# A change to a kernel

A Trainium2 kernel in Tile. Each change is traced through the code before it is run; then its result is given, and at the end why.

## The inputs

From the reference program:

~~~python
D_MODEL = 1024
BATCH = 1
SEQ = 512
DEPTH = 1
D_BRANCH = 512
N_BRANCHES = 3
EPS = 1e-6
GMLP_CHUNK = 128
GMLP_GROUPS = 4
GMLP_GDIM = D_BRANCH // GMLP_GROUPS
GLA_HEADS = 4
GLA_DK = D_BRANCH // 2 // GLA_HEADS
GLA_DV = D_BRANCH // GLA_HEADS
GLA_GATE_RANK = 16
GLA_GATE_TAU = 16.0
GLA_CHUNK = 64
DSA_HEADS = 4
DSA_HDIM = D_BRANCH // DSA_HEADS
DSA_IDX_HEADS = 4
DSA_IDX_DIM = 64
DSA_QBLOCK = 128
DSA_TOPK_MAX = 256
N_BUCKETS = 32
MAX_DISTANCE = 128
N_GROUPS = 4
EXPERTS_PER_GROUP = 4
N_EXPERTS = N_GROUPS * EXPERTS_PER_GROUP
D_EXPERT = 256
TOPK_IN_GROUP = 2
IN_SIZES = (
    D_BRANCH, D_BRANCH,
    GLA_HEADS * GLA_DK, GLA_HEADS * GLA_DK,
    GLA_HEADS * GLA_DV, GLA_HEADS * GLA_DV,
    GLA_GATE_RANK,
    DSA_HEADS * DSA_HDIM, DSA_HEADS * DSA_HDIM, DSA_HEADS * DSA_HDIM,
    DSA_IDX_HEADS * DSA_IDX_DIM, DSA_IDX_DIM, DSA_IDX_HEADS,
    N_BRANCHES * D_MODEL,
)
N_IN = sum(IN_SIZES)
kernel_name = "hybrid_gmlp_gla_dsa_hier_moe"
~~~

The reference program's inputs, by name, type and shape:

~~~text
x: float32 [1, 512, 1024]
c: float32 [1, 1024]
w_mod: float32 [1, 1024, 6144]
b_mod: float32 [1, 6144]
g_norm1: float32 [1, 1024]
g_norm2: float32 [1, 1024]
w_in: float32 [1, 1024, 7508]
gmlp_ln_g: float32 [1, 512]
gmlp_ln_b: float32 [1, 512]
gmlp_w_s: float32 [1, 4, 128, 128]
gmlp_b_s: float32 [1, 4, 128]
gla_w_gate2: float32 [1, 16, 256]
gla_b_gate: float32 [1, 256]
gla_norm_g: float32 [1, 128]
dsa_qnorm_g: float32 [1, 128]
dsa_knorm_g: float32 [1, 128]
rel_bias: float32 [32, 4]
w_branch: float32 [1, 3, 512, 1024]
b_branch_gate: float32 [1, 3, 1024]
w_out: float32 [1, 1024, 1024]
w_group: float32 [1, 1024, 4]
b_group: float32 [1, 4]
w_router: float32 [1, 1024, 16]
b_router: float32 [1, 16]
w_exp_gate: float32 [1, 16, 1024, 256]
w_exp_up: float32 [1, 16, 1024, 256]
w_exp_down: float32 [1, 16, 256, 1024]
~~~

## The kernel

This version passes the check below. Parts that the changes do not touch are left out, as marked.

~~~python
import math
from contextlib import ExitStack
from types import SimpleNamespace
import numpy as np
import concourse.bass as bass
import concourse.tile as tile
from concourse import mybir
from concourse.bass import ds
from concourse._compat import with_exitstack
FT = mybir.dt.float32
FR = mybir.dt.float32r
I32 = mybir.dt.int32
AF = mybir.ActivationFunctionType
OP = mybir.AluOpType
AX = mybir.AxisListType
PSUM = bass.MemoryType.PSUM
DRAM = bass.MemoryType.DRAM
S = 512
D = 1024
NT = 4
EPS = 1e-6
TOPK = 128
NEG = -1e30
OFF = -3e38
TILES_T = (["sp", "iq0", "iq1"] + [f"gq{i}" for i in range(2)] + [f"gk{i}" for i in range(2)]
           + [f"au{i}" for i in range(4)] + [f"ga{i}" for i in range(24)])
COLS = {"au": 0, "av": 512, "gq": 1024, "gk": 1280, "gv": 1536, "gr": 2048, "lr": 2560, "dq": 2576,
        "dk": 3088, "dv": 3600, "iq": 4112, "ik": 4368, "iw": 4432, "ga": 4436}
TOK = [n + str(i) for n in ("gv", "gr", "av", "dq", "dk", "dv") for i in range(2)]
C_IOTA, C_TOK, C_KC, C_KT, C_KE, C_KO, C_LST = 0, 128, 132, 180, 228, 276, 324
C_END = 452
PRE = 4
HOLD_FROM, HOLD_TO, AHEAD = 26, 96, 5
MODS = (2, 1, 4, 1, 1, 2)
LV = [1, 2, 4, 8, 16, 32, 64]
START = """
# ... lines 37 to 131 left out
def bcast(ap, n, off=0, p=128):
    return bass.AP(tensor=ap.tensor, offset=ap.offset + off, ap=[[0, p], [1, n]])
class Weave:
    def __init__(self):
        self.q, self.t, self.n = [], 0, 0
    def start(self, gen, delay=0):
        self.q.append((self.t + delay, self.n, gen))
        self.n += 1
    def tick(self):
        due = sorted(e for e in self.q if e[0] <= self.t)
        self.q = [e for e in self.q if e[0] > self.t]
        for _, n, g in due:
            d = next(g, None)
            if d is not None:
                self.q.append((self.t + d, n, g))
        self.t += 1
    def drain(self):
        while self.q:
            self.tick()
@with_exitstack
def trunk(ctx: ExitStack, tc: tile.TileContext, I, out, dbg=None):
    nc = tc.nc
    dbg = dbg or {}
    def dump(name, ap):
        if name in dbg:
            nc.sync.dma_start(dbg[name], ap)
    V, A, G, T, SY = nc.vector, nc.scalar, nc.gpsimd, nc.tensor, nc.sync
    consts = ctx.enter_context(tc.tile_pool(name="consts", bufs=1))
    dram = ctx.enter_context(tc.tile_pool(name="dram", bufs=1, space=DRAM))
    pmm = ctx.enter_context(tc.tile_pool(name="pmm", bufs=3, space=PSUM))
    pms = ctx.enter_context(tc.tile_pool(name="pms", bufs=5, space=PSUM))
    sm = ctx.enter_context(tc.tile_pool(name="sm", bufs=2))
    ph1 = ExitStack()
    def pool(name, st=ph1, bufs=1, side="left"):
        return st.enter_context(tc.tile_pool(name=name, bufs=bufs, side=side, reuse_waits="tile"))
# ... lines 167 to 176 left out
    BUFS = {"Y": 2, "YB": 2, "MG": 2, "T1": 1, "T2": 1, "T3": 1, "E": 2}
    def bank(name="ms"):
        return (pmm if name == "mm" else pms).tile([128, 512], FT, name="bank_" + name)
    def sml(name="s"):
        return sp_.tile([128, 512], FT, name=name, tag="s")
    def big(tag, name, dt=FT, n=2048):
        return {"Y": mp, "YB": mp, "T1": bp, "T2": bp}.get(tag, bt_).tile([128, n], dt, name=name, tag=tag, bufs=BUFS[tag])
    def pair(tag, name):
        return [big(tag, name + x, FR).rearrange("p (k t) -> p k t", k=4) for x in "hl"]
    def mm3(o, l, r, first, last, order=((0, 0), (0, 1), (1, 0))):
        for i, (a, b) in enumerate(order):
            T.matmul(o, l[a], r[b], start=first and i == 0, stop=last and i == 2)
    def rsqrt(dst, src, scale, n):
        t = sm.tile([128, n], FT, name="rs_t", tag="rs_t", bufs=3)
        V.tensor_scalar(t, src, scale, EPS, OP.mult, OP.add)
        G.tensor_tensor(dst, t, mhalf[:, 0:n], OP.pow)
    def split(hi, lo, src, eng=None, scale=None):
        if scale is None:
            A.activation(hi, src, AF.Copy)
            (eng or V).tensor_tensor(lo, src, hi.bitcast(FT), OP.subtract)
        else:
            A.activation(hi, src, AF.Copy, scale=scale)
            V.scalar_tensor_tensor(lo, src, scale, hi.bitcast(FT), OP.mult, OP.subtract)
    ident = consts.tile([128, 128], FT, name="ident")
    pv = consts.tile([128, 66], FT, name="pv")
    A.dma_start(pv, I["pv"])
    A.dma_start(ident, I["id"])
    mhalf = consts.tile([128, 16], FT, name="mhalf")
    ones_c = consts.tile([128, 128], FR, name="ones_c")
# ... lines 206 to 212 left out
    def load_mod(dc):
        t = big(("Y", "YB")[dc % 2], "wmod").rearrange("p (k h c) -> p k h c", k=8, h=2)
        a = I["w_mod"]
        for h in range(2):
            SY.dma_start(t[:, :, h, :], bass.AP(tensor=a.tensor, offset=a.offset + dc * 128 + 1024 * h,
                                                ap=[[8 * 6144, 128], [6144, 8], [1, 128]]))
        wmr.append(t)
    def load_unit(src, k):
        raw = ws.tile([128, 1024], FT, name="raw", bufs=3)
        SY.dma_start(raw.rearrange("p (k c) -> p k c", k=k), src)
        return raw
    def split_unit(raw, k, hl=None, eng=None):
        hi, lo = hl or (ws.tile([128, 1024], FR, name="whi"), ws.tile([128, 1024], FR, name="wlo"))
        split(hi, lo, raw, eng)
        return [t.rearrange("p (k c) -> p k c", k=k) for t in (hi, lo)]
    def first_load(i):
        first_raw[i] = load_unit(I["w_t"][i].rearrange("p (k c) -> p k c", k=8), 8)
    mgt = [big("MG", f"mg_{i}", FR) for i in range(2)]
    fu = {}
    def first_hi(i):
        fu[i] = [ws.tile([128, 1024], FR, name="whi"), ws.tile([128, 1024], FR, name="wlo")] if i < 4 else [mgt[j][:, (i - 4) * 1024:(i - 3) * 1024] for j in range(2)]
        A.activation(fu[i][0], first_raw[i], AF.Copy)
    def first_lo(i, eng):
        {"V": V, "G": G}[eng].tensor_tensor(fu[i][1], first_raw[i], fu[i][0].bitcast(FT), OP.subtract)
        fu[i] = [t.rearrange("p (k c) -> p k c", k=8) for t in fu[i]]
    wmm = sml("wmm").bitcast(mybir.dt.bfloat16)[:, 0:512]
    V.memset(wmm, 0.0)
    th = sm.tile([128, 8], FT, name="c_th")
    A.activation(th, pv[:, PV_C:PV_C + 8], AF.Tanh, scale=0.5)
    c_act = consts.tile([128, 8], FT, name="c_act")
    V.scalar_tensor_tensor(th, th, 1.0, pv[:, PV_C:PV_C + 8], OP.add, OP.mult)
    V.tensor_scalar(c_act, th, 0.5, None, OP.mult)
    bsc = consts.tile([128, 8], FT, name="bsc")
    V.tensor_scalar(bsc, pv[:, PV_SC:PV_SC + 8], 1.0, None, OP.add)
    bgh = consts.tile([128, 24], FT, name="bgh")
    V.tensor_scalar(bgh, pv[:, PV_BG:PV_BG + 24], 0.5, None, OP.mult)
    gqk = consts.tile([128, 1], FT, name="gqk")
    V.tensor_tensor(gqk, pv[:, PV_Q:PV_Q + 1], pv[:, PV_K:PV_K + 1], OP.mult)
    hT = [hp.tile([128, 8, 512], FR, name="hTh"), hp.tile([128, 8, 512], FR, name="hTl")]
    xnT = [big("T1", "xnT0").rearrange("p (k t) -> p k t", k=4), big("T2", "xnT1").rearrange("p (k t) -> p k t", k=4)]
    ss = sm.tile([128, 4], FT, name="ss", bufs=1)
    rstd = sm.tile([128, 4], FT, name="rstd1", bufs=1)
    xb_ = {}
    def x_sq(ti):
        A.activation(big("E", "scr", n=1024), xts[ti], AF.Square, accum_out=ss[:, ti:ti + 1])
    def x_rstd(ti):
        rsqrt(rstd[:, ti:ti + 1], ss[:, ti:ti + 1], 1.0 / D, 1)
    def x_norm(ti):
        V.tensor_scalar(xts[ti], xts[ti], rstd[:, ti:ti + 1], None, OP.mult)
    def x_t(ti, dcs=range(7)):
        for dc in dcs:
            if dc not in xb_:
                xb_[dc] = bank("mm" if dc in (1, 2, 4) else "ms")
            T.transpose(xb_[dc][:, ti * 128:(ti + 1) * 128], xts[ti][:, dc * 128:(dc + 1) * 128], ident)
    def x_evac(dc, eng):
        b, xn = xb_.pop(dc), xnT[dc // 4][:, dc % 4]
        if eng == "A":
            A.activation(xn, b, AF.Copy)
        else:
            V.tensor_copy(xn, b)
    md_ = {}
    def mod_products(dc):
        acc = sml("macc").rearrange("p (i h c) -> p i h c", i=2, h=2)
        pg = sml("mpg").rearrange("p (i h c) -> p i h c", i=2, h=2)
        for i in range(2):
            A.activation(pg[:, i], wmr[dc][:, 6 + i], AF.Copy, scale=c_act[:, 6 + i:7 + i])
        md_[dc] = acc, pg
    def mod_sums(dc, ks):
        acc, pg = md_[dc]
        for k in ks:
            V.scalar_tensor_tensor(acc[:, k % 2], wmr[dc][:, k], c_act[:, k:k + 1], pg[:, k] if k < 2 else acc[:, k % 2], OP.mult, OP.add)
        if 5 in ks:
            V.tensor_tensor(acc[:, 0], acc[:, 0], acc[:, 1], OP.add)
    def mod_column(dc):
        md = bank()
        for h in range(2):
            T.matmul(md[:, h:h + 1], md_[dc][0][:, 0, h], ones_c[:, 0:1].bitcast(FT), start=True, stop=True)
        md_[dc] = md
    mc_, hf_ = {}, {}
    def mod_scale(dc):
        md = md_[dc]
        mc = mc_[dc] = sm.tile([128, 2], FT, name="mc", bufs=3)
        V.tensor_scalar(mc[:, 1:2], md[:, 1:2], bsc[:, dc:dc + 1], pv[:, PV_G1 + dc:PV_G1 + dc + 1], OP.add, OP.mult)
        V.tensor_scalar(mc[:, 0:1], md[:, 0:1], pv[:, PV_SH + dc:PV_SH + dc + 1], None, OP.add)
    def h_hi(dc):
        A.activation(hT[0][:, dc], xnT[dc // 4][:, dc % 4], AF.Identity, bias=mc_[dc][:, 0:1], scale=mc_[dc][:, 1:2])
    def h_full(dc):
        hf_[dc] = sml("hf")
        V.tensor_scalar(hf_[dc], xnT[dc // 4][:, dc % 4], mc_[dc][:, 1:2], mc_[dc][:, 0:1], OP.mult, OP.add)
    def h_lo(dc, eng):
        {"V": V, "G": G}[eng].tensor_tensor(hT[1][:, dc], hf_.pop(dc), hT[0][:, dc].bitcast(FT), OP.subtract)
    sb = {}
    nf = [0] * 6
    def first_c(i, dc, q):
        if i not in sb:
            sb[i] = bank("mm" if i < 3 else "ms")
        w = fu[i][q == 1]
        T.matmul(sb[i], w[:, dc] if len(w.shape) == 3 else w[:, dc * 128:dc * 128 + 128], hT[q == 2][:, dc], start=nf[i] == 0, stop=nf[i] == 23)
        nf[i] += 1
    def load_xt(ti):
        SY.dma_start(xts[ti], I["x"][ti * 128:(ti + 1) * 128])
    def warm(n):
        b = bank()
        for _ in range(n):
            T.matmul(b, wmm[:, 0:128], wmm, start=True, stop=True)
    STEPS = {"Lx": load_xt, "Lm": load_mod, "Lu": first_load, "sq": x_sq, "rs": x_rstd, "sc": x_norm, "xt": x_t, "xs": lambda dc: [x_t(ti, (dc,)) for ti in range(NT)], "xe": x_evac,
# ... lines 319 to 327 left out
    TLr = c1.tile([128, 1280], FR, name="TLr")
    mk = c1.tile([128, 768], mybir.dt.uint8, name="mk")
    masks = [mk[:, 128 * i:128 * (i + 1)] for i in range(6)]
    neg0 = c1.tile([128, 128], FT, name="neg0")
    gnb = c1.tile([128, 128], FT, name="gnb")
    relt = sm.tile([32, 4], FT, name="relt", bufs=1)
    K = SimpleNamespace()
    def load_consts():
        K.tl0 = big("E", "tl0")
        SY.dma_start(K.tl0, I["tl"])
        K.wg2 = sml("wg2")[0:32, 0:256]
        G.memset(K.wg2, 0.0)
        SY.dma_start(K.wg2[0:16], I["wg2"])
        SY.dma_start(K.wg2[16:17], I["bg2"])
        K.t5 = sml("t5")
        SY.dma_start(K.t5[0:32, :], I["t5"])
        SY.dma_start(relt, I["rel"])
        SY.dma_start(neg0, I["neg"])
        SY.dma_start(gnb, bcast(I["gnorm"], 128))
    u_d = dram.tile([4, 640], FT, name="u_d")
    m_d = dram.tile([128, 4, 640], FT, name="m_d")
    mod_d = dram.tile([2, 1024], FT, name="mod_d")
    wv = Weave()
    R = SimpleNamespace()
    sc_t = [None]
    bg = []
    def fill(n):
        for _ in range(min(n, len(bg))):
            bg.pop(0)()
# ... lines 357 to 359 left out
    def add_units(lst):
        i0 = len(units)
        units.extend(lst)
        return list(range(i0, len(units)))
# ... lines 364 to 378 left out
    def need(us):
        while us and pos_["split"] <= us[-1]:
            prefetch(us[-1] + 1, us[-1] + 3)
    rounds_per_tick = [0]
    def chunk(us, fn):
        need(us)
        wv.tick()
        fn()
        n, u = 0, us[-1] + 1
        while u < len(units) and n < 2:
            n += units[u][0] == "w"
            u += 1
        prefetch(u, u + 3)
        fill(rounds_per_tick[0])
    def job_t(name, evac, *hl):
        us = add_units([("w", I["w_t"][TILES_T.index(name)].rearrange("p (k c) -> p k c", k=8), 8) + hl])
        def run():
            b = bank("mm" if us[0] else "ms")
            for hf in range(2):
                def go(hf=hf):
                    g = usplit[us[0]]
                    for kt in range(4 * hf, 4 * hf + 4):
                        mm3(b, [x[:, kt] for x in g], [x[:, kt] for x in hT], kt == 0, kt == 7)
                chunk(us, go)
            evac(b)
        jobs.append(run)
    def job_m(name, evac, hl=None):
        i = 2 * TOK.index(name)
        us = add_units([("w", I["w_m"][i + q].rearrange("p (k c) -> p k c", k=4), 4) + ((lambda q=q: hl(q),) if hl else ()) for q in range(2)])
        def run():
            for j in range(2):
                b = bank("mm")
                for t in range(2):
                    def go(t=t):
                        g = [usplit[u] for u in us]
                        ti = 2 * j + t
                        for kt in range(8):
                            mm3(b[:, t * 256:t * 256 + 256], [x[:, kt, ti * 128:(ti + 1) * 128] for x in hT],
                                [x[:, kt % 4] for x in g[kt // 4]], kt == 0, kt == 7)
                    chunk(us, go)
                evac(b.rearrange("p (t c) -> p t c", t=2), j)
        jobs.append(run)
    def job_a(hf, kt, q, fn):
        a = I["w_mod"]
        src = bass.AP(tensor=a.tensor, offset=a.offset + kt * 6144 + 2048 + 2048 * hf + 1024 * q, ap=[[8 * 6144, 128], [1, 1024]])
        add_units([(fn, src.rearrange("p (k c) -> p k c", k=1), 1)])
    def job_f(fn):
        jobs.append(fn)
    def go_all():
        while jobs:
            jobs.pop(0)()
    def indexer():
# ... lines 431 to 434 left out
        ik = [sp_.tile([128, 512], FR, name="ik" + x, tag="s") for x in "hl"]
# ... lines 436 to 456 left out
        iw = c1.tile([128, 16], FT, name="iw")
# ... lines 458 to 460 left out
        for ti in (1, 2, 3):
            wd = 128 * (ti + 1)
            sc = c1.tile([128, wd], FT, name=f"sc{ti}")
# ... lines 464 to 479 left out
            def rnd(sc=sc, r=0):
                m8 = sm.tile([128, 8], FT, name="m8", bufs=4)
                V.max(m8, sc)
                V.match_replace(sc, m8, sc, -3e38)
                if r == TOPK // 8 - 1:
                    V.tensor_scalar(sc, sc, -3e38, NEG, OP.not_equal, OP.mult)
# ... lines 486 to 494 left out
        uz = sm.tile([4, 128], FT, name="uz", bufs=1)
# ... lines 496 to 500 left out
    st = {}
# ... lines 502 to 524 left out
    def gla():
        ghl, gv, sg, yb = st["ghl"], st["gv"], st["sg"], st["yb"]
        P = c1.tile([128, 2, 256], FT, name="P")
        heads = c1.tile([128, 2], FT, name="heads")
# ... lines 529 to 533 left out
        def pairs(AD, E, lv):
            B = LV[lv]
# ... lines 536 to 548 left out
        def diagonal(AD, pr):
            b = bank()
            for ti in range(NT):
                T.matmul(b[:, 2 * ti:2 * ti + 2], pr[:, ti * 128:(ti + 1) * 128], heads, start=True, stop=True)
            for h in range(2):
                V.tensor_tensor(t4(AD[h]), ident[:, None, :].to_broadcast([128, 4, 128]),
                                b[:, h:8:2][:, :, None].to_broadcast([128, 4, 128]), OP.mult)
        def scale_k(E, lv, half):
            halves_ = lambda a: a.rearrange("p (n u b) -> p n u b", u=2, b=(LV + [128, 256])[lv])[:, :, 0]
            G.tensor_tensor(halves_(E), halves_(E), halves_(gqk_t[:, 1, half]), OP.mult)
        def scale_q(E, lv, half):
            B = (LV + [128, 256])[lv]
            odd = lambda a: a.rearrange("p (n u b) -> p n u b", u=2, b=B)[:, :, 1]
            q = gqk_t[:, 0, half]
            if lv > 6:
                V.tensor_tensor(odd(E), odd(E), odd(q), OP.mult)
            else:
                for h in range(2):
                    p_ = slice(64 * h, 64 * h + 64)
                    V.tensor_tensor(P[p_, h].rearrange("p (n b) -> p n b", b=B), odd(E[p_]), odd(q[p_]), OP.mult)
        def decay(E, grp, hc, ti):
            b = bank()
            parts = [(0, 512, grp * 512)]
            if grp and ti % 2:
                parts = [(0, 384, 512), (384, 128, 1024)]
            for o, n, c0 in parts:
                for k in range(2):
                    T.matmul(b[:, o:o + n], ghl[:, k, ti, hc], TLr[:, c0:c0 + n], start=k == 0, stop=k == 1)
            A.activation(E[:, :, ti * 128:(ti + 1) * 128], b.rearrange("p (l t) -> p l t", l=4), AF.Exp)
        def finish(half, AD, AO1, AO2):
            yts = []
            for q in range(2):
# ... lines 581 to 591 left out
                oss = sm.tile([128, 4], FT, name="oss")
# ... lines 593 to 596 left out
                ors = sm.tile([128, 4], FT, name="ors")
# ... lines 598 to 612 left out
        for half in range(2):
            hc = slice(half * 128, half * 128 + 128)
            AD = [c1.tile([128, 512], FT, name=f"AD{q}") for q in range(2)]
            AO1 = [c1.tile([128, 512], FT, name=f"AO1{q}") for q in range(2)]
            AO2 = [c1.tile([128, 256], FT, name=f"AO2{q}") for q in range(2)]
            pr = sml("pr")
            G.tensor_tensor(pr, gqk_t[:, 1, half], gqk_t[:, 0, half], OP.mult)
            for grp in range(2):
                E = big("E", "E").rearrange("p (l t) -> p l t", l=4)
# ... lines 622 to 675 left out
    def gmlp_ln():
# ... lines 677 to 688 left out
        mv = sm.tile([128, 4, 2], FT, name="bmv", bufs=1)
        rv = sm.tile([128, 4], FT, name="lrs", bufs=1)
        for ti in range(NT):
            bs = sm.tile([128, 6], FT, name="bst")
# ... lines 693 to 724 left out
    def ev_gk1(b):
        V.tensor_copy(gqk_t[:, 1, 1], b)
        dump("gqk", gqk_t)
    job_t("gk1", ev_gk1, lambda: (lambda t: (t[:, 0:1024], t[:, 1024:2048]))(big("T3", "gk_hl", FR)))
    def f():
        st["av"] = big("YB", "av").rearrange("p (t c) -> p t c", t=4)
        st["au"] = big("YB", "au").rearrange("p (t c) -> p t c", t=4)
    job_f(f)
    def av_hl(q):
        if q == 0:
            st["av_hl"] = [big("Y", "av_hl", FR) for _ in range(2)]
        return [t[:, 1024 * q:1024 * q + 1024] for t in st["av_hl"]]
    for i in range(2):
        def ev(b, j, i=i):
            A.activation(st["av"][:, 2 * j:2 * j + 2, i * 256:(i + 1) * 256], b, AF.Copy)
# ... lines 740 to 742 left out
        def ev(b, g=g):
            A.activation(st["au"][:, g], b, AF.Copy)
# ... lines 745 to 747 left out
    def f():
        st["gv"] = big("T2", "gv").rearrange("p (t c) -> p t c", t=4)
        st["sg"] = big("T3", "sg").rearrange("p (t c) -> p t c", t=4)
        st["yb"] = pair("YB", "yb")
        V.tensor_scalar(gnb, gnb, 0.5, None, OP.mult)
    for i in range(2):
        def ev(b, j, i=i):
            A.activation(st["gv"][:, 2 * j:2 * j + 2, i * 256:(i + 1) * 256], b, AF.Copy)
# ... lines 756 to 760 left out
        def ev(b, j, i=i):
            t = sml("gth").rearrange("p (t c) -> p t c", t=2)
            A.activation(t, b, AF.Tanh, scale=0.5)
            V.scalar_tensor_tensor(t, t, 1.0, b, OP.add, OP.mult)
            for q in range(2):
                G.tensor_tensor(st["sg"][:, 2 * j:2 * j + 2, i * 256 + q * 128:i * 256 + q * 128 + 128],
                                t[:, :, q * 128:(q + 1) * 128], gnb[:, None, :].to_broadcast([128, 2, 128]), OP.mult)
# ... lines 768 to 775 left out
                def go():
                    g = usplit[us[0]]
                    c = slice(q * 128, q * 128 + 128)
                    for k in range(4):
                        mm3(b, [x[:, k, c] for x in g], [x[:, k] for x in y], k == 0, k == 3)
# ... lines 781 to 794 left out
    def branch(n):
        for i in range(4):
            for q in range(2):
                dt = 2 * i + q
                def ev(b, dt=dt):
                    t = sml("gate")
                    A.activation(t, b, AF.Tanh, scale=0.5, bias=bgh[:, 8 * n + dt:8 * n + dt + 1])
                    st["gate", n, dt] = t
                job_t(f"ga{8 * n + dt}", ev)
                if n == 2:
                    some_mods(MODS[0])
            job_up(n, i)
    def f():
        st["mg"] = [big("MG", "mg").rearrange("p (k t) -> p k t", k=4) for _ in range(2)]
    job_f(f)
    branch(0)
    def f():
        st["qT"] = big("Y", "qT").rearrange("p (h t) -> p h t", h=4)
        st["kT"] = big("Y", "kT").rearrange("p (h t) -> p h t", h=4)
    job_f(f)
    def qk_norm(qr, nm, i, j):
# ... lines 816 to 819 left out
        s4 = sm.tile([128, 4], FT, name="qss")
        r4 = sm.tile([128, 4], FT, name="qrs")
# ... lines 822 to 833 left out
        else:
            A.activation(o, pi, AF.Copy)
    def mod_unit(hf, kt, q):
        def fn(raw):
            if (kt, q) == (0, 0):
                st["acc", hf] = big("E", "acc")
            st["accn", hf] = st.get(("accn", hf), 0) + 1
            acc = st["acc", hf]
            c = slice(1024 * q, 1024 * q + 1024)
            if kt == 0:
                V.tensor_scalar(acc[:, c], raw, c_act[:, 0:1], None, OP.mult)
            else:
                V.scalar_tensor_tensor(acc[:, c], raw, c_act[:, kt:kt + 1], acc[:, c], OP.mult, OP.add)
        return fn
    def mod_rows(hf):
# ... lines 849 to 852 left out
        hl = []
        def halves(j):
            if j > 3:
                return
            c = acc[:, j * 512:j * 512 + 512]
            h = [sp_.tile([128, 512], FR, name="acc" + x, tag="s") for x in "hl"]
            A.activation(h[0], c, AF.Copy)
            G.tensor_tensor(h[1], c, h[0].bitcast(FT), OP.subtract)
            hl.append(h)
# ... lines 862 to 864 left out
        for j in range(4):
# ... lines 866 to 877 left out
            if gain:
                V.scalar_tensor_tensor(o[:, s], bm, 1.0, o[:, s], OP.add, OP.mult)
            if hf == (j < 2):
                A.dma_start(mod_d[1 - hf:2 - hf, 512 * (j % 2):512 * (j % 2) + 512], bm[0:1])
            yield 1
    def router_consts():
# ... lines 884 to 905 left out
        V.tensor_tensor(R.brb, R.brb, b[:, 0:27], OP.add)
    mods = [(hf, kt, q) for hf in (1, 0) for kt in range(8) for q in range(2)]
    def some_mods(n):
        for _ in range(min(n, len(mods))):
            m = mods.pop(0)
            job_a(*m, mod_unit(*m))
    for nm in ("dq", "dk"):
        for i in range(2):
            def ev(b, j, i=i, nm=nm):
                qr = sml("qr")
                A.activation(qr, b.rearrange("p t c -> p (t c)"), AF.Copy)
                wv.start(qk_norm(qr, nm, i, j), 1)
            job_m(f"{nm}{i}", ev)
            if (nm, i) == ("dk", 0):
                def f():
                    while not st.get("gla_done"):
                        wv.tick()
                    st["dv"] = big("T3", "dv").rearrange("p (t c) -> p t c", t=4)
                job_f(f)
            if (nm, i) == ("dk", 1):
                some_mods(MODS[1])
    for i in range(2):
        def ev(b, j, i=i):
            A.activation(st["dv"][:, 2 * j:2 * j + 2, i * 256:(i + 1) * 256], b, AF.Copy)
        job_m(f"dv{i}", ev)
        some_mods(MODS[2])
    def attend(h, ti):
# ... lines 933 to 943 left out
        L = sml("L")
        V.scalar_tensor_tensor(L[:, 0:wd], b[:, 0:wd], 128 ** -0.5, bt[:, 384 - 128 * ti:512], OP.mult, OP.add)
        mx, nm, z, rz = [sm.tile([128, 1], FT, name=n, bufs=3) for n in ("mx", "nmx", "z", "rz")]
# ... lines 947 to 956 left out
        pT = sml("pT")
        A.activation(pT[:, 0:wd], pt[:, 0:wd], AF.Copy)
        yield 1
        yb_ = st["yc_b", h]
# ... lines 961 to 963 left out
        if ti == 3:
            yc = st["yc"]
            split(yc[0][:, h], yc[1][:, h], yb_)
            if h == 3:
                st["att_done"] = True
                dump("ych", yc[0].bitcast(FT))
                dump("ycl", yc[1].bitcast(FT))
    def f():
        fill(len(bg))
        st["yc"] = [big(t, "yc", FR).rearrange("p (k t) -> p k t", k=4) for t in ("T1", "T2")]
        n = 0
        for h in range(4):
            for ti in range(NT):
                wv.start(attend(h, ti), n + (2 if ti == 0 else 3))
                n += 1
# ... lines 979 to 982 left out
            def ev(b, dt=dt):
                t = sml("gate")
                A.activation(t, b, AF.Tanh, scale=0.5, bias=bgh[:, 8 + dt:8 + dt + 1])
                st["gate", 1, dt] = t
            job_t(f"ga{8 + dt}", ev)
            some_mods(MODS[3])
        job_up(1, i)
        some_mods(MODS[4])
    RAWS = ["E"] + ["X"] * 5 + ["MG", "MG", "T1", "T2"]
    NRAW = 2 * len(RAWS) + 2
    raws, ids = {}, {}
    wset = lambda e: e if e <= EX else e - 1
    EX, GL = 6, 13
    def expert_src(e, i):
        nm, k = (("w_eg", 8), ("w_eu", 8), ("w_ed", 2))[i]
        src = I[nm][e] if isinstance(e, int) else I[nm][ds(e, 1)].rearrange("e k f -> (e k) f")
        return src.rearrange("(p k) f -> p (k f)", k=k)
    SEQ = []
    for e in range(16):
        SEQ += [(e, 0), (e, 1)] + ([(e - 1, 4), (e - 1, 5)] if e else []) + [(e, 2), (e, 3)]
    SEQ += [(15, 4), (15, 5)]
    AT = {x: j for j, x in enumerate(SEQ)}
    held = []
    def load_raw(j, hold=False, eng=SY):
        if j >= 96:
            return
        if hold:
            held.append(j)
            return
        e, i = SEQ[j]
        if e >= PRE:
            if e not in ids:
                v = R.ex_i if e == EX else R.perm[:, e - PRE:e - PRE + 1]
                ids[e] = nc.sync.value_load(v[0:1], min_val=0, max_val=15)
            e = ids[e]
        if j >= NRAW:
            raws[j] = raws[j - NRAW]
        elif j >= 2 * len(RAWS):
            raws[j] = R.ep.tile([128, 1024], FT, name="raw_p")
        elif j % 2:
            raws[j] = raws[j - 1, 1]
        else:
            t = R.rawx.tile([128, 2048], FT, name="raw_x") if RAWS[j // 2] == "X" else big(RAWS[j // 2], "raw_e")
            raws[j], raws[j, 1] = t[:, 0:1024], t[:, 1024:2048]
        hf = i // 2 if i < 4 else i - 4
        if eng is SY and HOLD_FROM <= j < HOLD_TO:
            SY.value_load(raws[j - AHEAD][0:1, 0:1].bitcast(I32))
        eng.dma_start(raws[j], expert_src(e, i % 2 if i < 4 else 2)[:, hf * 1024:hf * 1024 + 1024])
    def load_x():
        st["x1"] = [big(t, "x1").rearrange("p (t c) -> p t c", t=2) for t in ("T1", "T2")]
        for j in range(2):
            SY.dma_start(st["x1"][j], I["x"][256 * j:256 * j + 256].rearrange("(t p) d -> p t d", p=128))
    def f():
        while not st.get("att_done"):
            wv.tick()
        st["mgs"] = [[big(t, "mgs", FR).rearrange("p (k t) -> p k t", k=4) for t in r] for r in (("Y", "Y"), ("YB", "YB"))]
        wv.start(mod_rows(1), 1)
        wv.start(mod_rows(0), 11)
# ... lines 1041 to 1043 left out
    def f():
# ... lines 1045 to 1048 left out
        R.sm2 = pool("sm2", ctx, 2, side="right")
        for n, shp, dt in (("cst", [C_LST], FT), ("wrs", [8, 27], FT), ("brb", [27], FT), ("ex_i", [1], I32), ("ssp", [4, 4], FT), ("ssum", [4], FT),
                           ("rs2", [4], FT), ("LG", [4, 27], FT), ("EL", [4, 22], FT), ("MT", [2, 4, 8], FT),
                           ("mem", [4, 20], FR), ("lst", [128], FR), ("tok", [4, 4], FR), ("e16", [4, 16], FT), ("e4", [4, 4], FT), ("z", [2, 4], FT), ("nmem", [4, 20], FT), ("mcol", [2, 8], FT), ("PC", [20, 10], FT), ("PP", [8, 10], FT), ("PL", [4, 10], FT),
                           ("tw", [16, 4, 4], FR), ("twx", [4, 4], FR), ("posx", [4], FT), ("eb", [10], FT), ("perm", [12], I32), ("key", [48], FT), ("pa", [4, 20], FT),
                           ("gs", [2, 3], FT), ("posL", [4], FT), ("twL", [4, 4, 2], FR), ("nov_i", [1], I32)):
            setattr(R, n, rp.tile([128] + shp, dt, name=n))
        G.memset(R.EL, OFF)
# ... lines 1057 to 1061 left out
        R.xg = pool("xgp", wps).tile([128, 1024], FT, name="xg")
        R.rawx = pool("rawx", ctx, bufs=5, side="right")
        for j in range(4):
            load_raw(j)
    jobs.insert(len(jobs) - 1, f)
    h2_d = dram.tile([512, 1024], FT, name="h2_d")
    X1 = lambda t: st["x1"][t // 2][:, t % 2]
    xT, part = {}, [0] * 4
    def out_evac(t, c0, n, b):
        c = slice(c0, c0 + n)
        u = sml("mx1")[:, 0:n]
        V.tensor_tensor(u, b, st["mod", 0][:, c], OP.mult)
        V.tensor_tensor(X1(t)[:, c], X1(t)[:, c], u, OP.add)
        sq = sml("sq2")[:, 0:n]
        A.activation(sq, X1(t)[:, c], AF.Square, scale=1.0 / 32, accum_out=R.ssp[:, t, part[t]:part[t] + 1])
        part[t] += 1
    def x1_t(t, c0, n, eng=None):
        b = bank()
        for i in range(0, n, 128):
            T.transpose(b[:, i:i + 128], X1(t)[:, c0 + i:c0 + i + 128], ident)
        d = sml("x1T")
        if eng is None:
            A.activation(d[:, 0:n], b[:, 0:n], AF.Copy)
        else:
            eng.tensor_copy(d[:, 0:n], b[:, 0:n])
        for i in range(0, n, 128):
            xT[t, (c0 + i) // 128] = d[:, i:i + 128]
    def logits(t, ks, last=7, b=None):
        b = b or bank()
        for k in ks:
            T.matmul(b[:, 0:27], xT.pop((t, k)), R.wrs[:, k], start=k in (0, 4), stop=k in (3, 7))
        if 3 in ks:
            V.tensor_copy(R.LG[:, t], b[:, 0:27])
        elif 7 in ks:
            V.tensor_tensor(R.LG[:, t], R.LG[:, t], b[:, 0:27], OP.add)
        return b
    def norm_pre(t):
        V.tensor_reduce(R.ssum[:, t:t + 1], R.ssp[:, t, 0:3], AX.X, OP.add)
    def norm2(t):
        s = R.sm2.tile([128, 1], FT, name="ms2")
        V.scalar_tensor_tensor(s, R.ssp[:, t, 3:4], EPS, R.ssum[:, t:t + 1], OP.add, OP.add)
        G.tensor_tensor(R.rs2[:, t:t + 1], s, mhalf[:, 0:1], OP.pow)
    def norm_lg(t):
        V.scalar_tensor_tensor(R.LG[:, t], R.LG[:, t], R.rs2[:, t:t + 1], R.brb, OP.mult, OP.add)
    def h2_gain(t, c0, n):
        c = slice(c0, c0 + n)
        G.tensor_tensor(R.xg[:, c], X1(t)[:, c], st["mod", 1][:, c], OP.mult)
    def h2_rows(t, hf, mode):
        s = slice(hf * 512, hf * 512 + 512)
        s2 = slice(1024 + hf * 512, 1024 + hf * 512 + 512)
        h2 = sml("h2")
        rs, sh = R.rs2[:, t:t + 1], st["mod", 0][:, s2]
        if mode[0] == "V":
            V.scalar_tensor_tensor(h2, X1(t)[:, s], rs, st["mod", 1][:, s], OP.mult, OP.mult)
        elif mode == "A":
            A.activation(h2, X1(t)[:, s], AF.Copy, scale=rs)
            G.tensor_tensor(h2, h2, st["mod", 1][:, s], OP.mult)
        elif mode == "gA":
            A.activation(h2, R.xg[:, s], AF.Copy, scale=rs)
        if mode == "gV":
            V.scalar_tensor_tensor(h2, R.xg[:, s], rs, sh, OP.mult, OP.add)
        else:
            def end(eng=G):
                eng.tensor_tensor(h2, h2, sh, OP.add)
                SY.dma_start(h2_d[t * 128:(t + 1) * 128, s], h2)
            if mode == "VV":
                return lambda: end(V)
            end()
            return
        SY.dma_start(h2_d[t * 128:(t + 1) * 128, s], h2)
    def out_rows(t):
        SY.dma_start(out[t * 128:(t + 1) * 128], X1(t))
    def route(t0):
# ... lines 1135 to 1138 left out
        r = R.sm2.tile([128, 2, 11], FT, name="rt_g")
# ... lines 1140 to 1146 left out
        m8 = R.sm2.tile([128, 2, 8], FT, name="rt_8")
# ... lines 1148 to 1150 left out
        r2 = R.sm2.tile([128, 2, 22], FT, name="rt_r")
# ... lines 1152 to 1156 left out
    def weights():
        e16, e4, z = R.e16, R.e4, R.z
        V.tensor_tensor(e16, R.EL[:, :, 0:16], R.MT[:, 1, :, 0:1].to_broadcast([128, 4, 16]), OP.subtract)
        V.tensor_tensor(e4, R.LG[:, :, 0:4], R.MT[:, 0, :, 0:1].to_broadcast([128, 4, 4]), OP.subtract)
        A.activation(e16, e16, AF.Exp)
        A.activation(e4, e4, AF.Exp)
        V.tensor_tensor(e16, e16, R.mem[:, :, 0:16].bitcast(FT), OP.mult)
        V.tensor_reduce(z[:, 0], e16, AX.X, OP.add)
        V.tensor_reduce(z[:, 1], e4, AX.X, OP.add)
        V.tensor_tensor(z[:, 0], z[:, 0], z[:, 1], OP.mult)
        V.reciprocal(z[:, 0], z[:, 0])
        V.tensor_tensor(R.PC[:, 0:16, 5:9].rearrange("p e t -> p t e"), e16, z[:, 0, :, None].to_broadcast([128, 4, 16]), OP.mult)
# ... lines 1169 to 1184 left out
    def last_half():
        x1_t(3, 512, 256)
        h2_gain(3, 512, 256)
        yield 1
# ... lines 1189 to 1194 left out
    def out_mm(t, g, kts):
        if (t, g) not in ob:
            ob[t, g] = bank("mm")
        for kt in kts:
            mm3(ob[t, g][:, 0:256], [m[kt // 4][:, kt % 4, t * 128:(t + 1) * 128] for m in st["mgs"]],
                [x[:, kt % 4] for x in usplit[us_o[2 * g + kt // 4]]], kt == 0, kt == 7)
    def half_t(t):
        x1_t(t, 0, 512)
        yield 2
        logits(t, range(4))
    def f():
# ... lines 1206 to 1208 left out
        for t, g in seq:
            parts = {(0, 0): [[(0, k7)]], (1, 0): [[(1, k7), (0, (7,)), (1, (7,))]]}.get((t, g), [[(t, range(4))], [(t, range(4, 8))]] if g > 1 else [[(t, range(8))]])
            for part_ in parts:
                def go():
                    for t_, kts in part_:
                        out_mm(t_, g, kts)
                chunk(us_o[:2 * g + 2], go)
            for t_ in {(0, 0): (), (1, 0): (0, 1)}.get((t, g), (t,)):
                if (t_, g) == (3, 3):
                    norm_pre(3)
                out_evac(t_, 256 * g, 256, ob[t_, g][:, 0:256])
            if g == 1:
                wv.start(half_t(t), 1)
            elif g == 3 and t < 3:
                wv.start(tile_chain(t), 1)
            if (t, g) == (2, 2):
                h2_gain(3, 0, 512)
            if (t, g) == (3, 2):
                wv.start(last_half(), 1)
            for j in {(3, 1): (2,), (0, 2): (3,), (1, 2): (4,), (0, 3): (5,), (1, 3): (6,), (2, 2): (7,), (3, 2): (8,)}.get((t, g), ()):
                load_raw(2 * j)
                load_raw(2 * j + 1)
    job_f(f)
    prefetch(1, 3)
# ... lines 1233 to 1235 left out
    def busy(n):
        for _ in range(n):
            T.matmul(wb, ones_c, ones_c[:, None, :].to_broadcast([128, 4, 128]), start=True, stop=True)
    wb = bank("mm")
    lb = logits(3, (4, 5))
    busy(3)
    wv.drain()
    wps.close()
    es = ExitStack()
    gp = pool("gp", es, bufs=5)
    ep = R.ep = pool("ep", es, bufs=2)
    wfull = {}
    def w_units(w, lo="VGVGVGVGVV"):
        r = lambda i: raws[AT[w, i]].rearrange("p (k c) -> p k c", k=4) if i < 4 else raws[AT[w, i]]
        gu, dn = [], []
        wfull[w] = gu, dn
        L = [{"V": V, "G": G}[c] for c in lo]
        def gu_unit(q, i):
            if len(gu) == q:
                gu.append([gp.tile([128, 2, 512], FR, name="gu" + x) for x in "hl"])
            c = slice(i * 256, i * 256 + 256)
            j = 2 * (q // 2) + i
            split(gu[q][0][:, :, c], gu[q][1][:, :, c], r(j)[:, 2 * (q % 2):2 * (q % 2) + 2], L[2 * q + i])
            if q % 2:
                load_raw(AT[w, j] + NRAW, hold="placed" not in st)
        def dn_unit(q):
            if w == 15:
                dn.append([gp.tile([128, 2, 512], FR, name="gu" + x).rearrange("p k c -> p (k c)") for x in "hl"])
            else:
                dn.append([ep.tile([128, 1024], FR, name=f"dn{x}{q}", bufs=1) for x in "hl"])
            split(dn[q][0], dn[q][1], r(4 + q), L[8 + q])
            load_raw(AT[w, 4 + q] + NRAW)
        return [lambda q=q, i=i: gu_unit(q, i) for q in range(4) for i in range(2)] + [lambda q=q: dn_unit(q) for q in range(2)]
    oh_, X_, wsl_, idx_, XT_, act_, aT_, yb_ = {}, {}, {}, {}, {}, {}, {}, {}
    NE = 17
    def one_hot(e, po=None):
        if po is None:
            po = R.PC[:, e, 0:4] if e < PRE else R.eb[:, 0:4] if e == EX else R.posx if e == EX + 1 else R.posL if e == GL else R.PP[:, wset(e) - PRE, 0:4]
        oh = sp_.tile([128, 512], FR, name="oh", tag="s").rearrange("p (t j) -> p t j", t=4)
        V.tensor_tensor(oh, R.cst[:, None, C_IOTA:C_IOTA + 128].to_broadcast([128, 4, 128]),
                        po[:, :, None].to_broadcast([128, 4, 128]), OP.is_equal)
        oh_[e] = oh
    def slot_rows(e, b=None):
        if b is None:
            b = bank()
            for ti in range(NT):
                T.matmul(b[:, 0:4], oh_[e][:, ti], R.tok[:, ti], start=ti == 0, stop=ti == 3)
        idx = R.sm2.tile([128, 1], I32, name="idx", bufs=8)
        V.tensor_copy(idx, b[:, 0:1])
        X = st["mod", 1][:, 0:1024] if e % 2 else ep.tile([128, 1024], FT, name="X", bufs=1)
        G.indirect_dma_start(X, None, h2_d, bass.IndirectOffsetOnAxis(idx[:, 0:1], 0))
        X_[e], idx_[e] = X, idx
    def slot_w(e):
        twe = R.twx if e in (EX, EX + 1) else R.tw[:, wset(e)]
        b, oh = bank(), oh_.pop(e)
        for ti in range(NT):
            T.matmul(b[:, 0:4], oh[:, ti], twe[:, ti], start=ti == 0, stop=ti == 3)
        wsl = R.sm2.tile([128, 2], FT, name="wsl", bufs=8)
        V.tensor_copy(wsl, b[:, 1:3])
        V.tensor_tensor(wsl[:, 0:1], wsl[:, 0:1], wsl[:, 1:2], OP.add)
        wsl_[e] = wsl
        return b
    def slots(e):
        if e < GL:
            slot_rows(e, slot_w(e))
            return
        slot_rows(e)
        b, oh = bank(), oh_.pop(e)
        for ti in range(NT):
            T.matmul(b[:, 0:8], oh[:, ti], R.twL[:, ti], start=ti == 0, stop=ti == 3)
        w8 = R.sm2.tile([128, 4, 2], FT, name="w8", bufs=1)
        V.tensor_copy(w8, b[:, 0:8].rearrange("p (e i) -> p e i", e=4))
        V.tensor_tensor(w8[:, :, 0], w8[:, :, 0], w8[:, :, 1], OP.add)
        wsl_[GL] = w8
    def x_rows(e):
        if e > GL:
            XT_[e] = XT_[GL]
            return
        X = X_.pop(e)
        XT_[e] = []
        for hf in range(2):
            XT = [ep.tile([128, 4, 128], FR, name="XT" + x, bufs=3) for x in "hl"]
            b = bank()
            for k in range(4):
                T.transpose(b[:, k * 128:(k + 1) * 128], X[:, 4 * hf + k::8], ident)
            split(XT[0], XT[1], b.rearrange("p (k t) -> p k t", k=4))
            XT_[e].append(XT)
    gb = {}
    def gate_up(e, kts):
        if e not in gb:
            gb[e] = bank("mm")
        for kt in kts:
            mm3(gb[e], [x[:, kt % 4] for x in XT_[e][kt // 4]], [x[:, kt % 2] for x in wfull[wset(e)][0][kt // 2]], kt == 0, kt == 7)
    def activate(e):
        b, act = gb.pop(e), sml("act")
        A.activation(act[:, 0:256], b[:, 0:256], AF.Silu)
        if e < GL:
            V.tensor_tensor(act[:, 0:256], act[:, 0:256], b[:, 256:512], OP.mult)
        else:
            V.scalar_tensor_tensor(act[:, 0:256], act[:, 0:256], wsl_[GL][:, e - GL, 0:1], b[:, 256:512], OP.mult, OP.mult)
        act_[e] = act
    def act_t(e):
        b, act = bank(), act_.pop(e)
        for k in range(2):
            T.transpose(b[:, k * 128:(k + 1) * 128], act[:, k:256:2], ident)
        aT = [sp_.tile([128, 512], FR, name="aT", tag="s")[:, 0:256].rearrange("p (k t) -> p k t", k=2) for _ in range(2)]
        split(aT[0], aT[1], b[:, 0:256].rearrange("p (k t) -> p k t", k=2))
        aT_[e] = aT
    def down(e, js=(0, 1)):
        dn, aT = wfull[wset(e)][1], aT_[e]
        y = st["mod", 0][:, 1024 * (min(e, GL) % 2):1024 * (min(e, GL) % 2) + 1024]
        for j in js:
# ... lines 1348 to 1351 left out
            for k in range(2):
                mm3(b, [x[:, k] for x in aT], [x[:, c] for x in dn[k]], e <= GL and k == 0, (e < GL or e == NE - 1) and k == 1)
            g = st["mod", 1][:, 1024 + 512 * j:1536 + 512 * j]
            if e < GL:
                V.scalar_tensor_tensor(y[:, c], b, wsl_[e][:, 0:1], g, OP.mult, OP.mult)
            elif e == NE - 1:
                V.tensor_tensor(y[:, c], b, g, OP.mult)
        if GL <= e < NE - 1:
            return
        e = min(e, GL)
        G.indirect_dma_start(out, bass.IndirectOffsetOnAxis(idx_[e][:, 0:1], 0), y, None, compute_op=OP.add)
    U = w_units(0, "GVGVGVVGGG")
    x1_t(3, 768, 256)
    busy(3)
    norm2(3)
    st.pop("h2")()
    h2_rows(3, 0, "gV")
    out_rows(3)
    h2_gain(3, 768, 256)
    logits(3, (6, 7), b=lb)
    norm_lg(3)
    rb, cb = bank(), bank()
    def ranks(tm):
        for tj in tm:
            for ti in range(tj, 4):
                T.matmul(rb[:, ti * 20:(ti + 1) * 20], R.lst if ti == tj else ones_c, R.mem[:, tj], start=tj == ti == 0, stop=tj == 3)
            T.matmul(cb[:, 0:20], ones_c, R.mem[:, tj], start=tj == 0, stop=tj == 3)
# ... lines 1379 to 1385 left out
    busy(8)
    load_raw(18)
    def flush(n):
        for j in held[:n]:
            load_raw(j, eng=A if SEQ[j][0] < PRE else SY)
        del held[:n]
    gs, gn = R.gs[:, 0], R.gs[:, 1]
    iota = lambda n, o=0: R.cst[:, C_IOTA + o:C_IOTA + o + n]
    def hi_lo(dst, src):
        V.tensor_copy(dst[..., 0], src)
        V.tensor_tensor(dst[..., 1], src, dst[..., 0].bitcast(FT), OP.subtract)
    def lightest():
        t3 = R.sm2.tile([128, 3], FT, name="g_t", bufs=1)
        m1 = R.sm2.tile([128, 1], FT, name="g_m", bufs=1)
# ... lines 1400 to 1403 left out
        t = R.sm2.tile([128, 2, 4, 10], FT, name="pl_t", bufs=1)
        g4 = lambda g: R.PC[:, 4 * g:4 * g + 4]
        for i in range(2):
            V.tensor_scalar(t[:, i], g4(2), gs[:, 2 * i:2 * i + 1], None, OP.mult)
# ... lines 1408 to 1425 left out
    SY.value_load(idx_[1][0:1, 0:1])
    for j in range(19, NRAW):
        load_raw(j)
    V.tensor_copy(R.PC[:, :, 4], cb[:, 0:20])
    one_hot(2)
    busy(12)
    weights()
    def choose(tiles):
        t = lambda n, *k: tiles.tile([128] + list(k), FT, name=n, bufs=1)
# ... lines 1435 to 1450 left out
    def overflow():
        t = lambda n, *k: R.sm2.tile([128] + list(k), FT, name=n, bufs=1)
# ... lines 1453 to 1505 left out
    lightest()
    st["placed"] = True
    flush(9)
    U[7]()
# ... lines 1510 to 1512 left out
    DN = U[8:]
    none = [lambda: None] * 8
    for e in range(NE - 1):
        U = none if e == EX else w_units(wset(e + 1))
# ... lines 1517 to 1543 left out
                slot_w(i)
        for d in DN[:1]:
            d()
        if e < 1:
            next(ov, None)
        gate_up(e, (6, 7))
        activate(e)
        for d in DN[1:]:
            d()
        if e < NE - 2:
            U[6]()
            U[7]()
        if e < 1:
            next(ov, None)
        DN = U[8:]
    e = NE - 1
    gate_up(e, (0, 1))
    act_t(e - 1)
    for d in U[4:8]:
# ... lines 1563 to 1577 left out
    def expert(rv):
        raw = []
        for i in range(3):
            raw.append(lp.tile([128, 2048], FT, name=f"raw{i}"))
            SY.dma_start(raw[i], expert_src(rv, i))
        oh = lp.tile([128, 4, 128], FR, name="oh")
# ... lines 1584 to 1588 left out
        idx = lp.tile([128, 1], I32, name="idx")
        V.tensor_copy(idx, b[:, 0:1])
        wsl = lp.tile([128, 2], FT, name="wsl")
        V.tensor_copy(wsl, b[:, 1:3])
        V.tensor_tensor(wsl[:, 0:1], wsl[:, 0:1], wsl[:, 1:2], OP.add)
        X = lp.tile([128, 1024], FT, name="X")
        G.indirect_dma_start(X, None, h2_d, bass.IndirectOffsetOnAxis(idx[:, 0:1], 0))
        gu = [lp.tile([128, 8, 512], FR, name="gu" + x) for x in "hl"]
        dn = [lp.tile([128, 2, 1024], FR, name="dn" + x) for x in "hl"]
        XT = [lp.tile([128, 8, 128], FR, name="XT" + x) for x in "hl"]
        for i in range(2):
            c = slice(i * 256, i * 256 + 256)
            split(gu[0][:, :, c], gu[1][:, :, c], raw[i].rearrange("p (k c) -> p k c", k=8))
        split(dn[0], dn[1], raw[2].rearrange("p (k c) -> p k c", k=2))
        for hf in range(2):
            b = bank()
            for k in range(4):
                T.transpose(b[:, k * 128:(k + 1) * 128], X[:, 4 * hf + k::8], ident)
            s = slice(4 * hf, 4 * hf + 4)
            split(XT[0][:, s], XT[1][:, s], b.rearrange("p (k t) -> p k t", k=4))
        b = bank("mm")
        for kt in range(8):
            mm3(b, [x[:, kt] for x in XT], [g[:, kt] for g in gu], kt == 0, kt == 7)
        act = lp.tile([128, 256], FT, name="act")
        A.activation(act, b[:, 0:256], AF.Silu)
# ... lines 1614 to 1617 left out
        aT = [lp.tile([128, 2, 128], FR, name="aT" + x) for x in "hl"]
        split(aT[0], aT[1], b[:, 0:256].rearrange("p (k t) -> p k t", k=2))
        y = lp.tile([128, 1024], FT, name="y")
        for j in range(2):
            b = bank("mm")
            c = slice(j * 512, j * 512 + 512)
            for k in range(2):
                mm3(b, [x[:, k] for x in aT], [d_[:, k, c] for d_ in dn], k == 0, k == 1)
            V.scalar_tensor_tensor(y[:, c], b, wsl[:, 0:1], st["mod", 1][:, 1024 + 512 * j:1536 + 512 * j], OP.mult, OP.mult)
        G.indirect_dma_start(out, bass.IndirectOffsetOnAxis(idx[:, 0:1], 0), y, None, compute_op=OP.add)
# ... lines 1628 to 1631 left out
def kernel(**inputs):
    import concourse.bacc as _bacc
    from concourse.bass_utils import run_bass_kernel_spmd as _run
    arrays = {f"in_{k}_dram": v for k, v in lay_out({k: np.asarray(v) for k, v in inputs.items()}).items()}
    nc = _bacc.Bacc("TRN2", target_bir_lowering=False, num_devices=1)
    I = {k[3:-5]: nc.dram_tensor(k, v.shape, mybir.dt.from_np(v.dtype), kind="ExternalInput").ap() for k, v in arrays.items()}
    out = nc.dram_tensor("out_0_dram", (S, D), FT, kind="ExternalOutput").ap()
    with tile.TileContext(nc) as tc:
        trunk(tc, I, out)
    r = _run(nc, [arrays], core_ids=[0])
    return r.results[0]["out_0_dram"].reshape(1, S, D)
~~~

## The check

Each version is built for the chip and then run in the instruction-level simulator with its race detector on. The run must end, and the outputs must be finite and agree with the reference within bounds. A version can fail by a data race, a semaphore race, a deadlock, NaN or inf, wrong values, a read of memory that it has not written, or a refusal by the build. The simulator fills memory that was never written with NaN and refuses most reads of bytes that still belong to an earlier tile. Tile gives a tile its slot at its first write; tiles of one tag take their slots in the order in which the code first writes them, while other ready work may be reordered; a deadlock over slots is found when the kernel is built.

## Change 1, to the kernel above

~~~diff
--- before.py
+++ after.py
@@ -990,17 +990,17 @@
         some_mods(MODS[4])
     RAWS = ["E"] + ["X"] * 5 + ["MG", "MG", "T1", "T2"]
     NRAW = 2 * len(RAWS) + 2
-    raws, ids = {}, {}
+    raws, ids, duo = {}, {}, {}
     wset = lambda e: e if e <= EX else e - 1
     EX, GL = 6, 13
     def expert_src(e, i):
         nm, k = (("w_eg", 8), ("w_eu", 8), ("w_ed", 2))[i]
         src = I[nm][e] if isinstance(e, int) else I[nm][ds(e, 1)].rearrange("e k f -> (e k) f")
         return src.rearrange("(p k) f -> p (k f)", k=k)
-    SEQ = []
+    SEQ = [(0, 0), (0, 1)]
     for e in range(16):
-        SEQ += [(e, 0), (e, 1)] + ([(e - 1, 4), (e - 1, 5)] if e else []) + [(e, 2), (e, 3)]
-    SEQ += [(15, 4), (15, 5)]
+        nxt = [(e + 1, 0), (e + 1, 1)] if e < 15 else []
+        SEQ += ([(e, 2), (e, 3)] + nxt if e == PRE - 1 else nxt + [(e, 2), (e, 3)]) + [(e, 4), (e, 5)]
     AT = {x: j for j, x in enumerate(SEQ)}
     held = []
     def load_raw(j, hold=False, eng=SY):
@@ -1017,13 +1017,16 @@
             e = ids[e]
         if j >= NRAW:
             raws[j] = raws[j - NRAW]
-        elif j >= 2 * len(RAWS):
-            raws[j] = R.ep.tile([128, 1024], FT, name="raw_p")
+            if j % 2 == 0:
+                duo[j] = duo[j - NRAW]
         elif j % 2:
             raws[j] = raws[j - 1, 1]
         else:
-            t = R.rawx.tile([128, 2048], FT, name="raw_x") if RAWS[j // 2] == "X" else big(RAWS[j // 2], "raw_e")
+            k = RAWS[j // 2] if j < 2 * len(RAWS) else "P"
+            t = {"X": lambda: R.rawx.tile([128, 2048], FT, name="raw_x"),
+                 "P": lambda: R.ep.tile([128, 2048], FT, name="raw_p", bufs=1)}.get(k, lambda: big(k, "raw_e"))()
             raws[j], raws[j, 1] = t[:, 0:1024], t[:, 1024:2048]
+            duo[j] = t
         hf = i // 2 if i < 4 else i - 4
         if eng is SY and HOLD_FROM <= j < HOLD_TO:
             SY.value_load(raws[j - AHEAD][0:1, 0:1].bitcast(I32))
@@ -1245,17 +1248,25 @@
     gp = pool("gp", es, bufs=5)
     ep = R.ep = pool("ep", es, bufs=2)
     wfull = {}
-    def w_units(w, lo="VGVGVGVGVV"):
+    def native(w):
+        return (1,)
+    def w_units(w):
         r = lambda i: raws[AT[w, i]].rearrange("p (k c) -> p k c", k=4) if i < 4 else raws[AT[w, i]]
         gu, dn = [], []
         wfull[w] = gu, dn
-        L = [{"V": V, "G": G}[c] for c in lo]
+        nat = native(w)
         def gu_unit(q, i):
+            hf = q // 2
+            if hf in nat:
+                if i == 0:
+                    t = duo[AT[w, 2 * hf]].rearrange("p (i k c) -> p k i c", i=2, k=4)
+                    gu.append([t[:, 2 * (q % 2):2 * (q % 2) + 2]])
+                return
             if len(gu) == q:
                 gu.append([gp.tile([128, 2, 512], FR, name="gu" + x) for x in "hl"])
             c = slice(i * 256, i * 256 + 256)
-            j = 2 * (q // 2) + i
-            split(gu[q][0][:, :, c], gu[q][1][:, :, c], r(j)[:, 2 * (q % 2):2 * (q % 2) + 2], L[2 * q + i])
+            j = 2 * hf + i
+            split(gu[q][0][:, :, c], gu[q][1][:, :, c], r(j)[:, 2 * (q % 2):2 * (q % 2) + 2])
             if q % 2:
                 load_raw(AT[w, j] + NRAW, hold="placed" not in st)
         def dn_unit(q):
@@ -1263,9 +1274,17 @@
                 dn.append([gp.tile([128, 2, 512], FR, name="gu" + x).rearrange("p k c -> p (k c)") for x in "hl"])
             else:
                 dn.append([ep.tile([128, 1024], FR, name=f"dn{x}{q}", bufs=1) for x in "hl"])
-            split(dn[q][0], dn[q][1], r(4 + q), L[8 + q])
+            split(dn[q][0], dn[q][1], r(4 + q))
+        return [lambda q=q, i=i: gu_unit(q, i) for q in range(4) for i in range(2)] + [lambda q=q: dn_unit(q) for q in range(2)]
+    def used(e):
+        w = wset(e)
+        if e == EX:
+            return
+        for hf in native(w):
+            for i in range(2):
+                load_raw(AT[w, 2 * hf + i] + NRAW, hold="placed" not in st)
+        for q in range(2):
             load_raw(AT[w, 4 + q] + NRAW)
-        return [lambda q=q, i=i: gu_unit(q, i) for q in range(4) for i in range(2)] + [lambda q=q: dn_unit(q) for q in range(2)]
     oh_, X_, wsl_, idx_, XT_, act_, aT_, yb_ = {}, {}, {}, {}, {}, {}, {}, {}
     NE = 17
     def one_hot(e, po=None):
@@ -1314,18 +1333,27 @@
         X = X_.pop(e)
         XT_[e] = []
         for hf in range(2):
-            XT = [ep.tile([128, 4, 128], FR, name="XT" + x, bufs=3) for x in "hl"]
+            nat = hf in native(wset(e))
+            XT = [ep.tile([128, 4, 128], FT, name="XTf", bufs=2)] if nat else [ep.tile([128, 4, 128], FR, name="XT" + x, bufs=2) for x in "hl"]
             b = bank()
             for k in range(4):
                 T.transpose(b[:, k * 128:(k + 1) * 128], X[:, 4 * hf + k::8], ident)
-            split(XT[0], XT[1], b.rearrange("p (k t) -> p k t", k=4))
+            b = b.rearrange("p (k t) -> p k t", k=4)
+            if nat:
+                A.activation(XT[0], b, AF.Copy)
+            else:
+                split(XT[0], XT[1], b)
             XT_[e].append(XT)
     gb = {}
     def gate_up(e, kts):
         if e not in gb:
             gb[e] = bank("mm")
         for kt in kts:
-            mm3(gb[e], [x[:, kt % 4] for x in XT_[e][kt // 4]], [x[:, kt % 2] for x in wfull[wset(e)][0][kt // 2]], kt == 0, kt == 7)
+            x, w = XT_[e][kt // 4], wfull[wset(e)][0][kt // 2]
+            if len(w) == 1:
+                T.matmul(gb[e], x[0][:, kt % 4], w[0][:, kt % 2], start=kt == 0, stop=kt == 7)
+            else:
+                mm3(gb[e], [t[:, kt % 4] for t in x], [t[:, kt % 2] for t in w], kt == 0, kt == 7)
     def activate(e):
         b, act = gb.pop(e), sml("act")
         A.activation(act[:, 0:256], b[:, 0:256], AF.Silu)
@@ -1360,7 +1388,7 @@
             return
         e = min(e, GL)
         G.indirect_dma_start(out, bass.IndirectOffsetOnAxis(idx_[e][:, 0:1], 0), y, None, compute_op=OP.add)
-    U = w_units(0, "GVGVGVVGGG")
+    U = w_units(0)
     x1_t(3, 768, 256)
     busy(3)
     norm2(3)
@@ -1550,6 +1578,7 @@
         activate(e)
         for d in DN[1:]:
             d()
+        used(e)
         if e < NE - 2:
             U[6]()
             U[7]()
~~~

### Trace

1. The hunks, in order.
- A `duo` dict is added beside `raws` and `ids`.
- `SEQ` is reordered: `(e+1,0),(e+1,1)` now precede `(e,2),(e,3)`, except at e = `PRE-1` = 3, and `(e,4),(e,5)` close each group.
- `load_raw`: jobs 20 and 21 share one `raw_p` tile [128,2048] with bufs=1. `duo[j]` keeps the whole tile for even j.
- `w_units`: half 1 (kt 4..7) is no longer split, and `gu` gets a one-element list with a view of `duo`. The `lo` engine list is gone, so the low parts go to VectorE.
- `used(e)` is new and takes over the reloads of half 1 and of the down weights.
- `x_rows`: half 1 writes an fp32 tile `XTf` (bufs=2), and `XTh`/`XTl` drop from 3 to 2.
- `gate_up`: kt 4..7 use one fp32 matmul.
- `U = w_units(0)`, and `used(e)` is called in the loop after `DN[1:]`.

2. New `SEQ` by hand.
- 0,1 (0,0/1); 2,3 (1,0/1); 4,5 (0,2/3); 6,7 (0,4/5); 8,9 (2,0/1); 10,11 (1,2/3); 12,13 (1,4/5); 14,15 (3,0/1); 16,17 (2,2/3); 18,19 (2,4/5).
- e = 3: 20,21 (3,2/3); 22,23 (4,0/1); 24,25 (3,4/5).
- For e >= 4 with base 26+6(e-4): `(e+1,0)` at base, `(e,2)` at +2, `(e,4)` at +4.
- e = 15 has no next, so its entries are 92..95. The total is 96, matching `if j >= 96: return`.
- Every pair starts on an even index, so `duo[AT[w, 2]]` exists and holds gate in columns 0..1023 and up in 1024..2047.

3. Are dynamic experts fetched before their index exists? `NRAW` = 22. Jobs 0..21 name only experts 0..3, so no `value_load` of `R.perm` occurs there. That explains the exception at e = 3. Jobs 22 and 23 are expert 4. They come from `load_raw(AT[0,0]+22, hold="placed" not in st)` and `AT[0,1]+22`. If traced before placement they are held until `flush(9)`, which follows `st["placed"] = True`. Expert 6 (`R.ex_i`) is first needed by job 32, in `used(1)`. The old order had (6,0) at 34, reloading slot 12, the old (1,4), in iteration 1's `DN`. The new request is in the same iteration, after `DN[1:]`, so no earlier. Expert 5 moves from iteration 0's `DN` (old job 28) to `used(0)` (job 26), also no earlier. The writers in `choose` and `overflow` are left out, but neither request moves ahead of its old place.

4. Does each reload find its predecessor, and the word of `raws[j - AHEAD]`?
- Iteration 0: `w_units(1)` q=1 loads 24,25 (slots 2,3). `used(0)` loads 26,27 (from 4,5) and 28,29 (from 6,7). The probes read raws 21,22,23,24, all present.
- Iteration 1: 30,31, then 32..35. Iteration 2: 36,37, then 38..41.
- Iteration 3: `AT[4,0]+22` = 44,45 come first, with probes on 39,40. Then `used(3)` loads 42,43 with probes 37,38, and 46,47 with probes 41,42. The inversion meets no missing key.
- Iteration 4: 48,49 probe 43,44. `used(4)` loads 50..53.
- Late: w = 11 gives `AT[11,2]+22` = 92 and `AT[11,4]+22` = 94,95; w = 12 gives 90,91 from its first half and nothing more.
All of 22..95 are requested exactly once.

5. Is a raw overwritten before its last reader is traced? Half 0 of w is read by the splits at q=0 and q=1. The reload of gate follows `gu_unit(1,0)` and that of up follows `gu_unit(1,1)`, each on its own 1024 columns. Half 1 is read by PE in `gate_up(e, (6, 7))`, printed above `used(e)`. The trips for kt 4,5 lie in left-out loop lines, but the accumulation closes at kt == 7. The down raws are read by `DN[:1]` and `DN[1:]`, both above `used(e)`. Tile then turns the write-after-read into a wait on PE or the split engines.

6. What of the shared weight set 6? `wset(6)` = `wset(7)` = 6. In iteration 6 `U = none` and `used(6)` returns at `if e == EX`. Thus `duo[40]` stays for `gate_up(7)`, and `used(7)` reloads 62..65 afterwards. `none[8:]` is empty, so `DN` in iteration 7 does nothing and the two slices are harmless.

7. Can the SP queue stall for ever? A reload waits on readers traced earlier, and those readers need loads issued earlier. For instance 44 waits on the w=4 splits, whose data came with 22. 50 waits on PE reading job 28, issued in `used(0)`. The probe for 44 waits on 39, issued in `used(2)`. Every edge points backwards.

8. Views and operands. `duo[...]` as `p (i k c) -> p k i c` is [128,4,2,256]; the slice gives two kt rows, and `w[0][:, kt % 2]` is [128,2,256], steps 1024 and 1. It has 512 moving columns into the 512-column bank. `busy` already streams a [128,4,128] operand into a [128,512] bank. The partition dimension remains dim 0. kt 4..7 map to k 0..3 of job (w,2/3), whose source slice is columns 1024.., k = 4..7. `X[:, 4 * hf + k::8]` supplies matching rows 8p+4+k. Output columns 0..255 are gate and 256..511 up, as `activate` reads.

9. Are both operands one dtype, with right flags? `XTf` is FT and written from PSUM by ScalarE Copy, legal. `raw_e`, `raw_x` and `raw_p` are all FT. Neither is fp32r, so no rounding producer is required. The start comes in `mm3` at kt 0 and the stop at fp32 kt 7. `mm3` passes start only for its first product. The Trainium skill's PSUM page says accumulation follows flags and `has_written` bits, and matmul results are fp32 in PSUM, so the mixed group adds properly. Dropping the hi/lo split loses no precision.

10. Slots. `raw_p` was 2×4 KiB and is now 1×8 KiB. `XT*` was 6×2 KiB and is now 4×2 + 2×2 KiB. The sum is unchanged. Each expert takes one `XTh`, one `XTl` and one `XTf`, so two experts are live where formerly only one and a half fit. `gp` now takes two pairs per expert from five. At w = 15 the down pairs add two more, and with w = 14's two that is six; the oldest readers were traced long before. No slot cycle appears.

11. First use and tail. `duo[4]` for w=0 is set by the load at (3,1) of the output loop; `duo[20]` is set by `range(19, NRAW)`, when `R.ep` exists. In the tail `U[4:8]` appends `gu[2]` and `gu[3]` at i == 0, in order. Left-out loop lines call U entries whose number and order the change keeps.

12. Weighing. No fault was found. The riskiest new access is PE reading half-1 raws directly while reloads target them; `used(e)`, placed after `gate_up(e, (6, 7))` and skipped for `EX`, closes it. The remaining doubt is the left-out loop body and the fp32/fp32r group in the builder. The forecast is that the version passes.

Verdict before the run: it passes the check (chance of passing: 85 in 100).

### Result

The version passed the check.

## Why change 1 passed

A near version read memory that it had not written, or went out of bounds:

~~~text
RuntimeError: Attempt to read data for sbuf tensor perm_4926 (id: 705) accessed memory that's potentially conflicting with
  - hTl_120 (line 251, id: 22)
~~~

From that version to this one:

~~~diff
--- before.py
+++ after.py
@@ -1000,5 +1000,6 @@
     SEQ = [(0, 0), (0, 1)]
     for e in range(16):
-        SEQ += ([(e + 1, 0), (e + 1, 1)] if e < 15 else []) + [(e, 2), (e, 3), (e, 4), (e, 5)]
+        nxt = [(e + 1, 0), (e + 1, 1)] if e < 15 else []
+        SEQ += ([(e, 2), (e, 3)] + nxt if e == PRE - 1 else nxt + [(e, 2), (e, 3)]) + [(e, 4), (e, 5)]
     AT = {x: j for j, x in enumerate(SEQ)}
     held = []
~~~

The easiest place to break was the job order around expert 4, the first expert whose index is read at run time. `load_raw` runs `nc.sync.value_load(v[0:1], ...)` on `R.perm` once `e >= PRE`, and `for j in range(19, NRAW): load_raw(j)` traces jobs 19, 20 and 21 with no hold, before `st["placed"] = True`.

In the near version the e = 3 trip put `(4, 0), (4, 1)` first, so they were jobs 20 and 21. Job 20 therefore read `R.perm` in that unheld loop. Its message names exactly this: a read of `perm_4926` over bytes of `hTl_120`. That the writer of `perm` comes later, in left-out lines, is likely. The only difference between the versions is the order of `SEQ`.

Here `[(e, 2), (e, 3)] + nxt if e == PRE - 1` makes jobs 20 and 21 `(3, 2), (3, 3)`, whose expert number is a Python constant. Expert 4 becomes jobs 22 and 23, requested through `hold="placed" not in st`; if held, `flush(9)` issues them after placement.

The rule that such a read is refused comes from the checker and its message. The direct fp32 use of half 1 holds because `used(e)` requests the reload after `gate_up(e, (6, 7))` and returns at `EX`, whose weight set expert 7 shares.

On a chip. No chip run of this version is shown, and a pass in the simulator leaves that open.

The trace in hindsight. The forecast was right. Step 3 decided it: it tied the exception at e = 3 to `NRAW` = 22 and to the index read of expert 4. The recount agrees: 96 jobs; experts 4, 5 and 6 first at 22, 26 and 32; `ep` space unchanged. Step 3 rested in part on left-out writers in `overflow`, and steps 5 and 11 on left-out loop lines that place kt 4 and 5 and the calls to `U`. The pass settles, for the build and the simulator, the doubts about the loop body and about one accumulation group that mixes fp32r and fp32 matmuls.

To carry over. When a prefetch order is changed, list the jobs issued before the data-dependent indices exist (here every job below `NRAW`), and check that each names an entry known at build time.
